# A change to a kernel

A Trainium2 kernel in Tile for eight cores. Each change is traced through the code before it is run; then its result is given, and at the end why.

## The inputs

From the reference program:

~~~python
D_MODEL = 1024
BATCH = 1
SEQ = 256
DEPTH = 1
D_MIX = D_MODEL
CONV_WIDTH = D_MIX // 2
CONV_GROUPS = 8
CONV_K = 3
GLA_WIDTH = D_MIX - CONV_WIDTH
GLA_HEADS = 4
GLA_DV = GLA_WIDTH // GLA_HEADS
GLA_DK = GLA_DV // 2
GLA_RANK = 16
GLA_NORMALIZER = 16.0
GLA_CHUNK = 64
N_EXPERTS = 32
TOP_K = 4
D_FF = D_MODEL
SWIGLU_LIMIT = 7.0
SWIGLU_ALPHA = 1.702
MOE_BLOCK = 256
RMS_EPS = 1e-5
D_IN = 3 * CONV_WIDTH + 2 * GLA_HEADS * GLA_DK + 2 * GLA_WIDTH + GLA_RANK
kernel_name = "hybrid_conv_gla_moe_block"
_drawn_inputs = setup_float32
def setup_float32(seed: int = 0) -> dict:
    key = jax.random.key(0)
    ks = jax.random.split(key, 17)
    f32 = jnp.float32
    def nrm(k, shape, scale):
        return jax.random.normal(k, shape, f32) * scale
    return {
        "x": nrm(ks[0], (BATCH, SEQ, D_MODEL), 1.0),
        "norm_mix_g": 1.0 + nrm(ks[1], (DEPTH, D_MODEL), 0.02),
        "w_in": nrm(ks[2], (DEPTH, D_MODEL, D_IN), D_MODEL ** -0.5),
        "conv_w": nrm(ks[3], (DEPTH, CONV_K, CONV_WIDTH), CONV_K ** -0.5),
        "w_gk_up": nrm(ks[4], (DEPTH, GLA_RANK, GLA_HEADS * GLA_DK), GLA_RANK ** -0.5),
        "b_gk_up": nrm(ks[5], (DEPTH, GLA_HEADS * GLA_DK), 0.1),
        "gla_norm_g": 1.0 + nrm(ks[6], (DEPTH, GLA_DV), 0.02),
        "w_out": nrm(ks[7], (DEPTH, D_MIX, D_MODEL), D_MIX ** -0.5),
        "norm_ffn_g": 1.0 + nrm(ks[8], (DEPTH, D_MODEL), 0.02),
        "w_router": nrm(ks[9], (DEPTH, D_MODEL, N_EXPERTS), D_MODEL ** -0.5),
        "b_router": nrm(ks[10], (DEPTH, N_EXPERTS), 0.01),
        "w_gate_up": nrm(ks[11], (DEPTH, N_EXPERTS, D_MODEL, 2 * D_FF), D_MODEL ** -0.5),
        "b_gate_up": nrm(ks[12], (DEPTH, N_EXPERTS, 2 * D_FF), 0.02),
        "w_down": nrm(ks[13], (DEPTH, N_EXPERTS, D_FF, D_MODEL), D_FF ** -0.5),
        "b_down": nrm(ks[14], (DEPTH, N_EXPERTS, D_MODEL), 0.02),
        "norm_final_g": 1.0 + nrm(ks[15], (D_MODEL,), 0.02),
    }
def setup_float32(seed=0):
    import zlib
    import numpy as np
    out = dict(_drawn_inputs(seed))
    spreads = {}
    factors = {'gla_norm_g': 3.248,
     'b_router': 2.917,
     'b_gate_up': 6.225,
     'b_down': 7.204,
     'norm_final_g': 2.868}
    for name, (base, spread) in spreads.items():
        noise = np.random.default_rng([zlib.crc32(name.encode()), seed]).standard_normal(out[name].shape)
        drawn = base * np.exp(spread * noise) if base else spread * noise
        out[name] = jnp.asarray(drawn.astype(out[name].dtype))
    for name, factor in factors.items():
        out[name] = (out[name] * factor).astype(out[name].dtype)
    return out
def setup_inputs():
    return {k: jnp.asarray(v).astype(jnp.bfloat16) for k, v in setup_float32(0).items()}
~~~

## The kernel

This version passes the check below. Lines that stand in the diff are not repeated here, as marked.

~~~python
# ... lines 1 to 5 stand in the diff
ALU = mybir.AluOpType
ACT = mybir.ActivationFunctionType
AX = mybir.AxisListType
EPS = 1e-5
GROUPS = [list(range(8))]
C = 64
def input_shard_spec():
    r8 = ("core_a", "core_b", "hbm")
    return {
        "conv_w": (None, None, r8),
        "w_gk_up": (None, None, ("core_a", "core_b")),
        "b_gk_up": (None, ("core_a", "core_b")),
        "gla_norm_g": (None, "hbm"),
        "w_gate_up": (None, r8, None, None),
        "b_gate_up": (None, r8, None),
        "w_down": (None, r8, None, None),
        "b_down": (None, r8, None),
    }
def kernel(tc, ins, outs):
# ... lines 25 to 30 stand in the diff
    x_d = ins["x"][0]
    out_d = outs[0][0]
    def dep(a, b):
        tc.add_manual_dep(a.ins, b.ins.name, mybir.DependencyInfo(mybir.DependencyClass.Sync, mybir.DependencyReason.DATA), reason="pace")
    def order(a, b):
        tc.add_manual_dep(a.ins, b.ins.name, mybir.DependencyInfo(mybir.DependencyClass.NoSync, mybir.DependencyReason.DATA), reason="order")
    with tc.sbuf_pool(name="sb", bufs=1) as sb, tc.sbuf_pool(name="wgu", bufs=7) as wgup, \
         tc.sbuf_pool(name="wk", bufs=2) as wk, tc.psum_pool(name="ps", bufs=8) as psp:
        def T(name, shape, dt=F32, tag=None):
# ... lines 40 to 70 stand in the diff
        xown = T("xown", [32, 1024], BF)
# ... lines 72 to 88 stand in the diff
            d = nc.sync.dma_start(out=out, in_=in_)
            if len(stream) >= 3:
                dep(d, stream[-3])
            stream.append(d)
        for e in range(4):
            src = ins["w_gate_up"][0, e].rearrange("(a p) c -> p a c", p=128)
            hv = []
            for h in range(2):
                t = wgup.tile([128, 4, 2048], BF, name="wt", tag="wt")
                for dt in range(4):
                    wload(t[:, dt, :], src[:, 4 * h + dt, :])
                hv.append(t)
            wgu.append(hv)
        for c in range(4):
            t = wgup.tile([128, 4, 8, 256], BF, name="wt", tag="wt")
            for e in range(4):
# ... lines 105 to 122 stand in the diff
        mc16 = T("mc16", [128, 128])
        G.tensor_scalar(mc16[:], mc[:], 1.0 / 16, None, ALU.mult)
        ms16 = T("ms16", [128, 128])
        G.affine_select(out=ms16[:], in_=ones_f[:], pattern=[[-1, 128]], compare_op=ALU.is_gt, fill=0.0, base=0, channel_multiplier=1)
# ... lines 127 to 133 stand in the diff
        io_s = T("io_s", [128, C])
        G.iota(io_s[:], pattern=[[1, C]], base=0, channel_multiplier=0, allow_small_or_imprecise_dtypes=True)
        ek_f = T("ek_f", [128, 16])
        V.tensor_reduce(ek_f[:], ident_f[:].rearrange("k (r m) -> k m r", r=8), axis=AX.X, op=ALU.add)
        ej = T("ej", [128, 2, 32], BF)
# ... lines 139 to 178 stand in the diff
                PE.matmul(p[0:m, :], wi[:, dt, c0:c0 + m], hT[:, dt, :], start=dt == 0, stop=dt == 7)
            return p
# ... lines 181 to 187 stand in the diff
        for j in range(2):
            PE.matmul(gg_ps[:, j, :], gkl[0:17, j * 128:(j + 1) * 128], wup[:], start=True, stop=True)
        la_a = T("la_a", [128, 2, 64])
        S.activation(la_a[:], gg_ps[:], ACT.Abs)
        la_m = T("la_m", [128, 2, 64])
        V.tensor_scalar(la_m[:], gg_ps[:], 0.0, None, ALU.min)
        S.activation(la_a[:], la_a[:], ACT.Exp, scale=-1.0)
        S.activation(la_a[:], la_a[:], ACT.Ln, bias=1.0)
        la = T("la", [128, 2, 128])
# ... lines 197 to 252 stand in the diff
            intra.append(PE.matmul(o_ps[:, j * 128:(j + 1) * 128], vt[:, j, :], sT[:, j, :], start=j == 0, stop=False, skip_group_check=True))
# ... lines 254 to 288 stand in the diff
                p = ps([128, 512])
# ... lines 290 to 296 stand in the diff
                cc.wait_inc(sem, inc, acquire=[dst])
            def ag(dst, src, sem):
                inc = cc.remote_dma_broadcast_einops(dst, src, remote_sem=sem, repeat="R (j p) f -> S (R p) j f", sizes={"j": 2})
                cc.wait_inc(sem, inc, acquire=[dst])
            a2a(rx[:], px[:], cc.sems[0])
            x1 = T("x1", [32, 1024])
            ss2 = T("ss2", [32, 2])
            for h in range(2):
                p = ps([32, 512])
                cs = slice(h * 512, (h + 1) * 512)
                PE.matmul(p[:], ident[0:32, 0:32], xown[:, cs], start=True, stop=False)
                for j in range(2):
                    PE.matmul(p[:], ej[:, j, :], rx[:, j, cs], start=False, stop=j == 1)
                S.activation(junk[0:32, cs], p[:], ACT.Square, accum_out=ss2[:, h:h + 1])
                V.tensor_copy(x1[:, cs], p[:])
            r2 = T("r2", [32, 1])
            V.tensor_tensor(r2[:], ss2[:, 0:1], ss2[:, 1:2], ALU.add)
            V.tensor_scalar(r2[:], r2[:], 1.0 / 1024, EPS, ALU.mult, ALU.add)
            G.tensor_tensor(r2[:], r2[:], mhalf[:], ALU.pow)
            hx = T("hx", [32, 1056], BF)
            wrg = T("wrg", [128, 8, 32])
            for dt in range(8):
                G.tensor_scalar(wrg[:, dt, :], wr_b[:, dt, :], vecT[:, 8 + dt:9 + dt], None, ALU.mult)
            x1t_ps = ps([128, 8, 32])
            for dt in range(8):
                PE.transpose(x1t_ps[:, dt, :], x1[:, dt * 128:(dt + 1) * 128], ident_f[0:32, 0:32])
            x1t = T("x1t", [128, 8, 32])
            S.copy(x1t[:], x1t_ps[:])
            V.scalar_tensor_tensor(hx[:, 0:1024], x1[:], r2[:], gffb[:], ALU.mult, ALU.mult)
            lg_ps = ps([32, 32])
            for dt in range(8):
                PE.matmul(lg_ps[:], x1t[:, dt, :], wrg[:, dt, :], start=dt == 0, stop=dt == 7)
            lg = T("lg", [32, 32])
            V.scalar_tensor_tensor(lg[:], lg_ps[:], r2[:], brb[:], ALU.mult, ALU.add)
            mx, mi = T("mx", [32, 8]), T("mi", [32, 8], U32)
            V.max(mx[:], lg[:])
            V.max_index(mi[:], mx[:], lg[:])
            mif = T("mif", [32, 4])
            V.tensor_copy(mif[:], mi[:, 0:4])
            nm = T("nm", [32, 1])
            V.tensor_scalar(nm[:], mx[:, 0:1], -1.0, None, ALU.mult)
            ex, es = T("ex", [32, 4]), T("es", [32, 1])
            S.activation(ex[:], mx[:, 0:4], ACT.Exp, bias=nm[:], accum_out=es[:])
            V.reciprocal(es[:], es[:])
            V.tensor_scalar(ex[:], ex[:], es[:], None, ALU.mult)
            eq = T("eq", [32, 4, 32])
            V.tensor_tensor(eq[:], io_s[0:32, 0:32].unsqueeze(1).to_broadcast([32, 4, 32]), mif[:].unsqueeze(2).to_broadcast([32, 4, 32]), ALU.is_equal)
            V.tensor_tensor(eq[:], eq[:], ex[:].unsqueeze(2).to_broadcast([32, 4, 32]), ALU.mult)
            gsum = T("gsum", [32, 32])
            V.tensor_reduce(gsum[:], eq[:].rearrange("p k e -> p e k"), axis=AX.X, op=ALU.add)
            V.tensor_copy(hx[:, 1024:1056], gsum[:])
            ag(hall[:], hx[:], cc.sems[1])
            gf = T("gf", [128, 2, 4])
            V.tensor_copy(gf[:], hall[:, :, bass.ds(1024 + 4 * pid_v, 4)])
            mk = T("mk", [128, 2, 4], BF)
# ... lines 352 to 358 stand in the diff
            V.tensor_tensor(po[:], po[:], pos_ps[:], ALU.add)
            sel = T("sel", [128, 2, 4, C], BF)
            selg = T("selg", [128, 2, 4, C], BF)
            for j in range(2):
# ... lines 363 to 376 stand in the diff
                for j in range(2):
                    PE.transpose(p[:, st, j * 128:(j + 1) * 128], selg[:, j, 2 * st:2 * st + 2].rearrange("p e s -> p (e s)"), ident[:])
            V.tensor_copy(selT[:], p[:])
# ... lines 380 to 385 stand in the diff
                    PE.matmul(o, bgu[:, ft * 128:(ft + 1) * 128], ind[:, e, :], start=ft % 8 == 0, stop=False, skip_group_check=True)
# ... lines 387 to 393 stand in the diff
                V.tensor_scalar(um, up[:], 7.0, -7.0, ALU.min, ALU.max)
                V.scalar_tensor_tensor(um, um, 1.0, gm, ALU.add, ALU.mult)
# ... lines 396 to 402 stand in the diff
                do = wk.tile([128, 2, 256], BF, name="do")
                for st in range(2):
                    p = ps([128, 256])
                    for h in range(2):
                        e = 2 * st + h
                        o = p[64 * h:64 * h + 64, :]
                        PE.matmul(o, ind[:, e, :], bd[:, cs], start=True, stop=False, skip_group_check=True)
                        for ft in range(8):
                            PE.matmul(o, acts[:, e, ft, :], wd[c][:, e, ft, :], start=False, stop=ft == 7, skip_group_check=True)
                    (V.tensor_copy if st else S.copy)(do[:, st, :], p[:])
                py = wk.tile([128, 2, 256], BF, name="py")
                for j in range(2):
                    p = ps([128, 256])
                    for st in range(2):
                        PE.matmul(p[:], selT[:, st, j * 128:(j + 1) * 128], do[:, st, :], start=st == 0, stop=st == 1)
# ... lines 418 to 432 stand in the diff
~~~

## The check

Each version is built for the chip and then run in the instruction-level simulator with its race detector on. The run must end, and the outputs must be finite and agree with the reference within bounds. A version can fail by a data race, a semaphore race, a deadlock, NaN or inf, wrong values, a read of memory that it has not written, or a refusal by the build. The simulator fills memory that was never written with NaN and refuses most reads of bytes that still belong to an earlier tile. Tile gives a tile its slot at its first write; tiles of one tag take their slots in the order in which the code first writes them, while other ready work may be reordered; a deadlock over slots is found when the kernel is built.

## Change 1, to the kernel above

~~~diff
--- before.py
+++ after.py
@@ -1,5 +1,6 @@
 from concourse import mybir
 import concourse.bass as bass
+FH = mybir.dt.float16
 BF = mybir.dt.bfloat16
 F32 = mybir.dt.float32
 U32 = mybir.dt.uint32
@@ -25,6 +26,7 @@
     nc = tc.nc
     V, S, PE, G = nc.vector, nc.scalar, nc.tensor, nc.gpsimd
     pid = nc.sync.partition_id()
+    pid_a = nc.scalar.partition_id()
     pid_v = nc.vector.partition_id()
     head = pid // 2
     other = pid + 1 - 2 * (pid % 2)
@@ -40,31 +42,45 @@
             return sb.tile(shape, dt, name=name, tag=tag or name)
         def ps(shape, dt=F32):
             return psp.tile(shape, dt, name="ps", tag="ps")
+        S.preload_act_table_set("natural_log_exp_and_others")
+        ones_b = T("ones_b", [128, 512], BF)
+        V.memset(ones_b[:], 1.0)
+        ones_f = T("ones_f", [128, 128])
+        G.memset(ones_f[:], 1.0)
+        ident_f = T("ident_f", [128, 128])
+        G.affine_select(out=ident_f[:], in_=ones_f[:], pattern=[[-1, 128]], compare_op=ALU.is_equal, fill=0.0, base=0, channel_multiplier=1)
+        identh = T("identh", [128, 128], FH)
+        V.tensor_copy(identh[:], ident_f[:])
+        ident = T("ident", [128, 128], BF)
+        V.tensor_copy(ident[:], ident_f[:])
+        epst = T("epst", [128, 1])
+        V.memset(epst[:], EPS)
         x_sb = T("x_sb", [128, 2, 1024], BF, "s0")
-        for j in range(2):
-            nc.sync.dma_start(out=x_sb[:, j, :], in_=x_d[j * 128:(j + 1) * 128, :])
-        vec = T("vec", [32, 128], BF)
-        V.memset(vec[:], 0.0)
-        S.dma_start(out=vec[0:8, :], in_=ins["norm_mix_g"][0].rearrange("(a p) -> a p", p=128))
-        S.dma_start(out=vec[8:16, :], in_=ins["norm_ffn_g"][0].rearrange("(a p) -> a p", p=128))
-        S.dma_start(out=vec[16:19, 0:64], in_=ins["conv_w"][0])
-        S.dma_start(out=vec[19:20, 64:128], in_=ins["gla_norm_g"][:, :])
-        wup_b = T("wup_b", [17, 64], BF)
-        S.dma_start(out=wup_b[0:16, :], in_=ins["w_gk_up"][0])
-        S.dma_start(out=wup_b[16:17, :], in_=ins["b_gk_up"][:, :])
+        vecA = T("vecA", [8, 128], BF)
+        nc.sync.dma_start(out=x_sb[:, 0, :], in_=x_d[0:128, :])
+        S.dma_start(out=x_sb[:, 1, :], in_=x_d[128:256, :])
+        S.dma_start(out=vecA[:], in_=ins["norm_mix_g"][0].rearrange("(a p) -> a p", p=128))
         wi = T("wi", [128, 8, 528], BF, "s2")
         wv = ins["w_in"][0].rearrange("(a p) c -> p a c", p=128)
-        def ldw(dst, n, off):
-            return nc.sync.dma_start(out=wi[:, :, dst:dst + n], in_=wv[:, :, bass.ds(off, n)])
-        nc.sync.dma_start(out=wi[:, :, 512:528], in_=wv[:, :, 3072:3088])
-        ldw(192, 64, 1792 + 64 * head)
-        ldw(64, 64, 1536 + 64 * head)
-        ldw(256, 64, 2048 + 64 * other)
-        ldw(320, 64, 2048 + 64 * pid)
-        ldw(448, 64, 2560 + 64 * pid)
-        ldw(0, 64, 64 * pid)
-        ldw(384, 64, 1024 + 64 * pid)
-        ldw(128, 64, 512 + 64 * pid)
+        def ldw(eng, dst, n, off):
+            return eng.dma_start(out=wi[:, :, dst:dst + n], in_=wv[:, :, off if isinstance(off, slice) else bass.ds(off, n)])
+        ldw(S, 512, 16, slice(3072, 3088))
+        ldw(nc.sync, 192, 64, 1792 + 64 * head)
+        ldw(nc.sync, 256, 64, 2048 + 64 * other)
+        ldw(nc.sync, 320, 64, 2048 + 64 * pid)
+        ldw(S, 64, 64, 1536 + 64 * (pid_a // 2))
+        ldw(S, 0, 64, 64 * pid_a)
+        ldw(nc.sync, 128, 64, 512 + 64 * pid)
+        ldw(nc.sync, 384, 64, 1024 + 64 * pid)
+        ldw(nc.sync, 448, 64, 2560 + 64 * pid)
+        wup_b = T("wup_b", [17, 64], BF)
+        G.dma_start(out=wup_b[0:16, :], in_=ins["w_gk_up"][0])
+        G.dma_start(out=wup_b[16:17, :], in_=ins["b_gk_up"][:, :])
+        vecB = T("vecB", [32, 128], BF)
+        G.memset(vecB[:], 0.0)
+        G.dma_start(out=vecB[0:8, :], in_=ins["norm_ffn_g"][0].rearrange("(a p) -> a p", p=128))
+        G.dma_start(out=vecB[16:19, 0:64], in_=ins["conv_w"][0])
+        G.dma_start(out=vecB[19:20, 64:128], in_=ins["gla_norm_g"][:, :])
         wo = T("wo", [128, 1024], BF)
         nc.sync.dma_start(out=wo[0:64, :], in_=ins["w_out"][0][bass.ds(64 * pid, 64), :])
         nc.sync.dma_start(out=wo[64:128, :], in_=ins["w_out"][0][bass.ds(512 + 64 * pid, 64), :])
@@ -72,17 +88,17 @@
         nc.sync.dma_start(out=xown[0:16, :], in_=x_d[bass.ds(16 * pid, 16), :])
         nc.sync.dma_start(out=xown[16:32, :], in_=x_d[bass.ds(128 + 16 * pid, 16), :])
         wr_b = T("wr_b", [128, 8, 32], BF)
-        S.dma_start(out=wr_b[:], in_=ins["w_router"][0].rearrange("(a p) c -> p a c", p=128))
+        nc.sync.dma_start(out=wr_b[:], in_=ins["w_router"][0].rearrange("(a p) c -> p a c", p=128))
         brb = T("brb", [32, 32], BF)
-        S.dma_start(out=brb[:], in_=ins["b_router"][:, :].to_broadcast([32, 32]))
         gffb = T("gffb", [32, 1024], BF, "s4")
-        S.dma_start(out=gffb[:], in_=ins["norm_ffn_g"][:, :].to_broadcast([32, 1024]))
         bgu = T("bgu", [128, 2048], BF)
         G.memset(bgu[:], 0.0)
-        S.dma_start(out=bgu[0:4, :], in_=ins["b_gate_up"][0])
         bd = T("bd", [128, 1024], BF)
         G.memset(bd[:], 0.0)
-        S.dma_start(out=bd[0:4, :], in_=ins["b_down"][0])
+        G.dma_start(out=brb[:], in_=ins["b_router"][:, :].to_broadcast([32, 32]))
+        G.dma_start(out=gffb[:], in_=ins["norm_ffn_g"][:, :].to_broadcast([32, 1024]))
+        G.dma_start(out=bgu[0:4, :], in_=ins["b_gate_up"][0])
+        G.dma_start(out=bd[0:4, :], in_=ins["b_down"][0])
         wgu, wd = [], []
         stream = []
         def wload(out, in_):
@@ -105,18 +121,8 @@
                 src = ins["w_down"][0, e].rearrange("(a p) c -> p a c", p=128)
                 wload(t[:, e], src[:, :, c * 256:(c + 1) * 256])
             wd.append(t)
-        ones_f = T("ones_f", [128, 128])
-        V.memset(ones_f[:], 1.0)
-        ones_b = T("ones_b", [128, 128], BF)
-        V.memset(ones_b[:], 1.0)
         mhalf = T("mhalf", [32, 1])
         V.memset(mhalf[:], -0.5)
-        epst = T("epst", [128, 1])
-        V.memset(epst[:], EPS)
-        ident_f = T("ident_f", [128, 128])
-        G.affine_select(out=ident_f[:], in_=ones_f[:], pattern=[[-1, 128]], compare_op=ALU.is_equal, fill=0.0, base=0, channel_multiplier=1)
-        ident = T("ident", [128, 128], BF)
-        V.tensor_copy(ident[:], ident_f[:])
         mc = T("mc", [128, 128])
         G.affine_select(out=mc[:], in_=ones_f[:], pattern=[[1, 128]], compare_op=ALU.is_ge, fill=0.0, base=0, channel_multiplier=-1)
         G.memset(mc[0:64, 64:128], 0.0)
@@ -127,7 +133,7 @@
         G.memset(ms16[64:128, 0:64], 0.0)
         G.tensor_scalar(ms16[:], ms16[:], 1.0 / 16, None, ALU.mult)
         lp = T("lp", [128, 128], BF)
-        G.affine_select(out=lp[:], in_=ones_b[:], pattern=[[1, 128]], compare_op=ALU.is_gt, fill=0.0, base=0, channel_multiplier=-1)
+        G.affine_select(out=lp[:], in_=ones_b[:, 0:128], pattern=[[1, 128]], compare_op=ALU.is_gt, fill=0.0, base=0, channel_multiplier=-1)
         ind = T("ind", [128, 4, C], BF)
         G.memset(ind[:], 1.0)
         G.affine_select(out=ind[:], in_=ind[:], pattern=[[-1, 4], [0, C]], compare_op=ALU.is_equal, fill=0.0, base=0, channel_multiplier=1)
@@ -139,40 +145,50 @@
         G.memset(ej[:], 0.0)
         for j in range(2):
             V.tensor_copy(ej[:, j, 16 * j:16 * j + 16], ek_f[:])
+        def warm(n, after=None):
+            t = ps([128, 512])
+            for _ in range(n):
+                m = PE.matmul(t[:], ones_b[:, 0:128], ones_b[:], start=True, stop=True)
+                if after is not None:
+                    order(m, after)
+                after = m
+            return after
+        wm = warm(20)
         ss = T("ss", [128, 2])
         junk = T("junk", [128, 1024], BF)
         junk2 = T("junk2", [128, 1024], BF, "s3")
         S.activation(junk[:], x_sb[:, 0, :], ACT.Square, accum_out=ss[:, 0:1])
         V.scalar_tensor_tensor(junk2[:], x_sb[:, 1, :], 1.0, x_sb[:, 1, :], ALU.mult, ALU.mult, accum_out=ss[:, 1:2])
         rstd = T("rstd", [128, 2])
+        xn = T("xn", [128, 2, 1024], FH, "s1b")
         S.activation(rstd[:], ss[:], ACT.Ln, scale=1.0 / 1024, bias=epst[:])
         S.activation(rstd[:], rstd[:], ACT.Exp, scale=-0.5)
-        rb_ps = ps([128, 256])
-        diag = T("diag", [128, 2, 128])
-        for j in range(2):
-            V.tensor_scalar(diag[:, j, :], ident_f[:], rstd[:, j:j + 1], None, ALU.mult)
-            PE.matmul(rb_ps[:, j * 128:(j + 1) * 128], ones_f[:], diag[:, j, :], start=True, stop=True)
-        rb = T("rb", [128, 256])
-        S.copy(rb[:], rb_ps[:])
+        for j in range(2):
+            V.tensor_scalar(xn[:, j, :], x_sb[:, j, :], rstd[:, j:j + 1], None, ALU.mult)
+        va_ps = ps([128, 8], BF)
+        PE.transpose(va_ps[:], vecA[:], ident[0:8, 0:8])
+        gmix = T("gmix", [128, 8])
+        V.tensor_copy(gmix[:], va_ps[:])
+        hT = T("hT", [128, 8, 256], FH, "s1")
+        last = None
+        for q in range(4):
+            xt_ps = ps([128, 2, 256], FH)
+            for k in range(2):
+                dt = 2 * q + k
+                for j in range(2):
+                    last = PE.transpose(xt_ps[:, k, j * 128:(j + 1) * 128], xn[:, j, dt * 128:(dt + 1) * 128], identh[:])
+                if k == 0:
+                    V.tensor_scalar(hT[:, dt, :], xt_ps[:, k, :], gmix[:, dt:dt + 1], None, ALU.mult)
+                else:
+                    S.activation(hT[:, dt, :], xt_ps[:, k, :], ACT.Copy, scale=gmix[:, dt:dt + 1])
         vec_ps = ps([128, 32], BF)
-        PE.transpose(vec_ps[:], vec[:], ident[0:32, 0:32])
+        PE.transpose(vec_ps[:], vecB[:], ident[0:32, 0:32])
         vecT = T("vecT", [128, 32])
         V.tensor_copy(vecT[:], vec_ps[:])
         mxw = T("mxw", [128, 12, 256], F32, "mx")
         mxn = iter(range(12))
         def M():
             return mxw[:, next(mxn), :]
-        hT = T("hT", [128, 8, 256], BF, "s1")
-        for half in range(2):
-            xt_ps = ps([128, 4, 256], BF)
-            for q in range(4):
-                dt = half * 4 + q
-                for j in range(2):
-                    PE.transpose(xt_ps[:, q, j * 128:(j + 1) * 128], x_sb[:, j, dt * 128:(dt + 1) * 128], ident[:])
-                if half == 0:
-                    V.tensor_scalar(hT[:, dt, :], xt_ps[:, q, :], vecT[:, dt:dt + 1], None, ALU.mult)
-                else:
-                    S.activation(hT[:, dt, :], xt_ps[:, q, :], ACT.Copy, scale=vecT[:, dt:dt + 1])
         def proj(c0, m):
             p = ps([128, 256])
             for dt in range(8):
@@ -181,7 +197,7 @@
         gk_ps = proj(512, 16)
         gkl = T("gkl", [32, 256])
         V.memset(gkl[:], 1.0)
-        V.tensor_tensor(gkl[0:16, :], gk_ps[0:16, :], rb[0:16, :], ALU.mult)
+        V.tensor_copy(gkl[0:16, :], gk_ps[0:16, :])
         wup = T("wup", [17, 64])
         V.tensor_copy(wup[:], wup_b[:])
         gg_ps = ps([128, 2, 64])
@@ -197,56 +213,52 @@
         G.memset(la[:], 0.0)
         V.tensor_tensor(la[:, :, 64:128], la_m[:], la_a[:], ALU.subtract)
         kt = T("kt", [128, 2, 64])
-        vt = T("vt", [128, 2, 128], BF)
+        vt = T("vt", [128, 2, 128])
         for j in range(2):
             p = ps([128, 192])
             for dt in range(8):
                 PE.matmul(p[:], hT[:, dt, j * 128:(j + 1) * 128], wi[:, dt, 192:384], start=dt == 0, stop=dt == 7)
-            S.activation(kt[:, j, :], p[:, 0:64], ACT.Copy, scale=rstd[:, j:j + 1])
-            S.activation(vt[:, j, :], p[:, 64:192], ACT.Copy, scale=rstd[:, j:j + 1])
-        e1, e2, e3 = M(), M(), M()
-        for c0, e in ((0, e1), (128, e2), (384, e3)):
-            p = proj(c0, 128)
-            V.tensor_tensor(e, p[:], rb[:], ALU.mult)
+            S.copy(kt[:, j, :], p[:, 0:64])
+            V.tensor_copy(vt[:, j, :], p[:, 64:192])
         bT_ps = ps([128, 256])
         br_ps = ps([128, 2, 64])
         for j in range(2):
             PE.matmul(bT_ps[:, j * 128:(j + 1) * 128], la[:, j, :], mc16[:], start=True, stop=True)
             PE.matmul(br_ps[:, j, :], ms16[:], la[:, j, 64:128], start=True, stop=True)
         eb, enb, er = M(), M(), T("er", [128, 2, 64])
+        S.activation(er[:], br_ps[:], ACT.Exp)
         S.activation(eb, bT_ps[:], ACT.Exp)
         S.activation(enb, bT_ps[:], ACT.Exp, scale=-1.0)
-        S.activation(er[:], br_ps[:], ACT.Exp)
-        qd, kd = T("qd", [128, 256], BF), T("kd", [128, 256], BF)
-        G.memset(qd[:], 0.0)
-        G.memset(kd[:], 0.0)
-        V.scalar_tensor_tensor(qd[64:128, :], e1[64:128, :], 0.125, eb[64:128, :], ALU.mult, ALU.mult)
-        V.tensor_tensor(kd[64:128, :], e2[64:128, :], enb[64:128, :], ALU.mult)
-        kx = T("kx", [128, 2, 2, 128], BF)
+        kx = T("kx", [128, 2, 2, 128])
         G.memset(kx[:], 0.0)
         for c in range(2):
             r = slice(64 * c, 64 * c + 64)
-            V.tensor_tensor(kx[r, :, c, 64:128], kt[r], er[r], ALU.mult)
-        sT = T("sT", [128, 2, 128], BF)
+            G.tensor_tensor(kx[r, :, c, 64:128], kt[r], er[r], ALU.mult)
+        p1 = proj(0, 128)
+        p2 = proj(128, 128)
+        hi, lo = slice(64, 128), slice(0, 64)
+        qd, kd = T("qd", [128, 256]), T("kd", [128, 256])
+        G.memset(qd[:], 0.0)
+        G.memset(kd[:], 0.0)
+        V.scalar_tensor_tensor(qd[hi, :], p1[hi, :], 0.125, eb[hi, :], ALU.mult, ALU.mult)
+        V.tensor_tensor(kd[hi, :], p2[hi, :], enb[hi, :], ALU.mult)
+        kv_ps = [ps([128, 128]) for _ in range(3)]
+        for n in range(3):
+            PE.matmul(kv_ps[n][:], kx[:, n // 2, n % 2, :], vt[:, n // 2, :], start=True, stop=True)
+        sT = T("sT", [128, 2, 128])
         for j in range(2):
             p = ps([128, 128])
             cs = slice(j * 128, (j + 1) * 128)
             PE.matmul(p[:], kd[:, cs], qd[:, cs], start=True, stop=True)
             V.tensor_tensor(sT[:, j, :], p[:], mc[:], ALU.mult)
-        st_f = None
-        st_b = []
+        st = []
         for n in range(3):
-            p = ps([128, 128])
-            PE.matmul(p[:], kx[:, n // 2, n % 2, :], vt[:, n // 2, :], start=True, stop=True)
             f = T(f"st_f{n}", [128, 128])
             if n == 0:
-                V.tensor_copy(f[:], p[:])
+                S.copy(f[:], kv_ps[n][:])
             else:
-                V.scalar_tensor_tensor(f[:], st_f[:], eb[:, 64 * n + 63:64 * n + 64], p[:], ALU.mult, ALU.add)
-            b = T(f"st_b{n}", [128, 128], BF)
-            G.tensor_copy(b[:], f[:])
-            st_f = f
-            st_b.append(b)
+                V.scalar_tensor_tensor(f[:], st[-1][:], eb[:, 64 * n + 63:64 * n + 64], kv_ps[n][:], ALU.mult, ALU.add)
+            st.append(f)
         o_ps = ps([128, 256])
         intra = []
         for j in range(2):
@@ -254,35 +266,36 @@
         order(intra[1], intra[0])
         for n in range(1, 4):
             cs = slice(64 * n, 64 * n + 64)
-            order(PE.matmul(o_ps[:, cs], st_b[n - 1][:], qd[:, cs], start=False, stop=True, skip_group_check=True), intra[n // 2])
+            order(PE.matmul(o_ps[:, cs], st[n - 1][:], qd[:, cs], start=False, stop=True, skip_group_check=True), intra[n // 2])
         o2 = T("o2", [128, 256], BF)
         S.activation(o2[:], o_ps[:], ACT.Square)
         so_ps = ps([128, 256])
-        PE.matmul(so_ps[:], ones_b[:], o2[:], start=True, stop=True)
+        PE.matmul(so_ps[:], ones_b[:, 0:128], o2[:], start=True, stop=True)
         ro = M()
-        S.activation(ro, so_ps[:], ACT.Ln, scale=1.0 / 128, bias=epst[:])
-        S.activation(ro, ro, ACT.Exp, scale=-0.5)
-        hi = slice(64, 128)
+        S.activation(ro[hi], so_ps[hi, :], ACT.Ln, scale=1.0 / 128, bias=epst[hi])
+        S.activation(ro[hi], ro[hi], ACT.Exp, scale=-0.5)
+        p3 = proj(384, 128)
         gs, gd = M(), M()
-        S.activation(gd[hi], e3[hi], ACT.Exp, scale=-1.0)
-        V.tensor_scalar(gd[hi], gd[hi], 1.0, None, ALU.add)
-        V.reciprocal(gd[hi], gd[hi])
-        V.scalar_tensor_tensor(gs[hi], e3[hi], vecT[hi, 19:20], gd[hi], ALU.mult, ALU.mult)
-        yT = T("yT", [128, 256], BF)
-        V.tensor_tensor(gs[hi], gs[hi], ro[hi], ALU.mult)
-        V.tensor_tensor(yT[hi], o_ps[hi], gs[hi], ALU.mult)
-        lo = slice(0, 64)
-        uc, cv = T("uc", [64, 258]), M()[0:64, :]
+        V.tensor_scalar(gd[hi], p3[hi, :], -1.0, 80.0, ALU.mult, ALU.min)
+        S.activation(gd[hi], gd[hi], ACT.Exp)
+        S.activation(gd[hi], gd[hi], ACT.Ln, bias=1.0)
+        S.activation(gd[hi], gd[hi], ACT.Exp, scale=-1.0)
+        V.scalar_tensor_tensor(gs[hi], p3[hi, :], vecT[hi, 19:20], gd[hi], ALU.mult, ALU.mult)
+        yT = T("yT", [128, 256], FH)
+        V.tensor_tensor(gs[hi], gs[hi], o_ps[hi, :], ALU.mult)
+        V.tensor_tensor(yT[hi], gs[hi], ro[hi], ALU.mult)
+        uc, cv, ug = T("uc", [64, 258]), M()[0:64, :], M()[0:64, :]
         G.memset(uc[:, 0:2], 0.0)
-        G.tensor_tensor(uc[:, 2:258], e1[lo], e3[lo], ALU.mult)
+        S.copy(ug, p1[lo, :])
+        V.tensor_tensor(uc[:, 2:258], ug, p3[lo, :], ALU.mult)
         G.tensor_scalar(cv, uc[:, 0:256], vecT[lo, 16:17], None, ALU.mult)
         V.scalar_tensor_tensor(cv, uc[:, 1:257], vecT[lo, 17:18], cv, ALU.mult, ALU.add)
         V.scalar_tensor_tensor(cv, uc[:, 2:258], vecT[lo, 18:19], cv, ALU.mult, ALU.add)
-        V.tensor_tensor(yT[lo], cv, e2[lo], ALU.mult)
-        px = T("px", [128, 2, 1024], BF, "s0")
-        rx = T("rx", [128, 2, 1024], BF)
+        V.tensor_tensor(yT[lo], cv, p2[lo, :], ALU.mult)
+        px = T("px", [128, 2, 1024], FH, "s0")
+        rx = T("rx", [128, 2, 1024], FH)
         hall = T("hall", [128, 2, 1056], BF)
-        oall = T("oall", [128, 2, 1024], BF)
+        oall = T("oall", [128, 2, 1026], BF)
         ry = [T(f"ry{c}", [128, 2, 256], BF) for c in range(4)]
         for j in range(2):
             for h in range(2):
@@ -290,7 +303,7 @@
                 cs = slice(h * 512, (h + 1) * 512)
                 PE.matmul(p[:], yT[:, j * 128:(j + 1) * 128], wo[:, cs], start=True, stop=True)
                 (V.tensor_copy if h else S.copy)(px[:, j, cs], p[:])
-        cc_cm = tc.collective(replica_groups=GROUPS, shared_outs=[rx[:], hall[:], oall[:]] + [r[:] for r in ry], sems=7)
+        cc_cm = tc.collective(replica_groups=GROUPS, shared_outs=[rx[:], hall[:], oall[:]] + [r[:] for r in ry], sems=10)
         with cc_cm as cc:
             def a2a(dst, src, sem):
                 inc = cc.remote_dma_broadcast_einops(dst, src, remote_sem=sem, rearrange="R (S p) j f -> S (R p) j f")
@@ -352,7 +365,7 @@
             V.tensor_scalar(mk[:], gf[:], 0.0, None, ALU.is_gt)
             pos_ps = ps([128, 2, 4])
             PE.matmul(pos_ps[:, 0, :], lp[:], mk[:, 0, :], start=True, stop=True)
-            PE.matmul(pos_ps[:, 1, :], ones_b[:], mk[:, 0, :], start=True, stop=False)
+            PE.matmul(pos_ps[:, 1, :], ones_b[:, 0:128], mk[:, 0, :], start=True, stop=False)
             PE.matmul(pos_ps[:, 1, :], lp[:], mk[:, 1, :], start=False, stop=True)
             po = T("po", [128, 2, 4])
             V.tensor_scalar(po[:], mk[:], -1000.0, 1000.0, ALU.mult, ALU.add)
@@ -363,14 +376,7 @@
                 V.tensor_tensor(sel[:, j], po[:, j].unsqueeze(2).to_broadcast([128, 4, C]), io_s[:].unsqueeze(1).to_broadcast([128, 4, C]), ALU.is_equal)
             for j in range(2):
                 G.tensor_tensor(selg[:, j], sel[:, j], gf[:, j].unsqueeze(2).to_broadcast([128, 4, C]), ALU.mult)
-            xg = T("xg", [128, 8, 256], BF, "s0")
-            for q in range(4):
-                p = ps([128, 2, 256])
-                for k in range(2):
-                    dt = 2 * q + k
-                    for j in range(2):
-                        PE.matmul(p[:, k, :], hall[:, j, dt * 128:(dt + 1) * 128], sel[:, j].rearrange("p e s -> p (e s)"), start=j == 0, stop=j == 1)
-                (V.tensor_copy if q % 2 else S.copy)(xg[:, 2 * q:2 * q + 2, :], p[:])
+            xg = T("xg", [128, 4, 8, C], BF, "s0")
             selT = T("selT", [128, 2, 256], BF)
             p = ps([128, 2, 256], BF)
             for st in range(2):
@@ -380,6 +386,11 @@
             mow = T("mow", [128, 2, 3, 8, C], F32, "mx")
             acts = T("acts", [128, 4, 8, C], BF, "s2")
             for e in range(4):
+                p = ps([128, 8, C])
+                for dt in range(8):
+                    for j in range(2):
+                        PE.matmul(p[:, dt, :], hall[:, j, dt * 128:(dt + 1) * 128], sel[:, j, e, :], start=j == 0, stop=j == 1)
+                (V.tensor_copy if e % 2 else S.copy)(xg[:, e], p[:])
                 gp, up = ps([128, 8, C]), ps([128, 8, C])
                 for ft in range(16):
                     o = (gp if ft < 8 else up)[:, ft % 8, :]
@@ -387,7 +398,7 @@
                 for dt in range(8):
                     for ft in range(16):
                         o = (gp if ft < 8 else up)[:, ft % 8, :]
-                        PE.matmul(o, wgu[e][dt // 4][:, dt % 4, ft * 128:(ft + 1) * 128], xg[:, dt, e * C:(e + 1) * C], start=False, stop=dt == 7, skip_group_check=True)
+                        PE.matmul(o, wgu[e][dt // 4][:, dt % 4, ft * 128:(ft + 1) * 128], xg[:, e, dt, :], start=False, stop=dt == 7, skip_group_check=True)
                 gm, sg, um = (mow[:, e % 2, i] for i in range(3))
                 V.tensor_scalar(gm, gp[:], 7.0, None, ALU.min)
                 S.activation(sg, gm, ACT.Sigmoid, scale=1.702)
@@ -396,7 +407,8 @@
                 V.tensor_tensor(acts[:, e], um, sg, ALU.mult)
             gfin = T("gfin", [32, 1024], BF, "s4")
             G.dma_start(out=gfin[:], in_=ins["norm_final_g"][:].unsqueeze(0).to_broadcast([32, 1024]))
-            x2 = T("x2", [32, 1024], F32, "s1")
+            r3 = T("r3", [32, 1])
+            res = T("res", [128, 2, 1024], BF, "s1")
             ss3 = T("ss3", [32, 4])
             for c in range(4):
                 cs = slice(c * 256, (c + 1) * 256)
@@ -418,15 +430,21 @@
                     (V.tensor_copy if j else S.copy)(py[:, j, :], p[:])
                 a2a(ry[c][:], py[:], cc.sems[2 + c])
                 p = ps([32, 256])
+                PE.matmul(p[:], ident_f[0:32, 0:32], x1[:, cs], start=True, stop=False)
                 for j in range(2):
-                    PE.matmul(p[:], ej[:, j, :], ry[c][:, j, :], start=j == 0, stop=j == 1)
-                V.tensor_tensor(x2[:, cs], p[:], x1[:, cs], ALU.add)
-                S.activation(junk[0:32, cs], x2[:, cs], ACT.Square, accum_out=ss3[:, c:c + 1])
-            r3 = T("r3", [32, 1])
-            V.tensor_reduce(r3[:], ss3[:], axis=AX.X, op=ALU.add)
-            V.tensor_scalar(r3[:], r3[:], 1.0 / 1024, EPS, ALU.mult, ALU.add)
-            G.tensor_tensor(r3[:], r3[:], mhalf[:], ALU.pow)
-            of = T("of", [32, 1024], BF, "s3")
-            V.scalar_tensor_tensor(of[:], x2[:], r3[:], gfin[:], ALU.mult, ALU.mult)
-            ag(oall[:], of[:], cc.sems[6])
-        nc.sync.dma_start(out=out_d.rearrange("(j q) d -> q j d", q=128), in_=oall[:])
+                    PE.matmul(p[:], ej[:, j, :], ry[c][:, j, :], start=False, stop=j == 1)
+                S.activation(junk[0:32, cs], p[:], ACT.Square, accum_out=ss3[:, c:c + 1])
+                of = wk.tile([32, 258], BF, name="of")
+                V.tensor_tensor(of[:, 0:256], p[:], gfin[:, cs], ALU.mult)
+                w = 256
+                if c == 2:
+                    V.tensor_reduce(r3[:], ss3[:, 0:3], axis=AX.X, op=ALU.add)
+                    V.tensor_scalar(r3[:], r3[:], 1.0 / 1024, EPS, ALU.mult, ALU.add)
+                if c == 3:
+                    V.scalar_tensor_tensor(r3[:], ss3[:, 3:4], 1.0 / 1024, r3[:], ALU.mult, ALU.add)
+                    G.tensor_tensor(of[:, 256:258].bitcast(F32), r3[:], mhalf[:], ALU.pow)
+                    w = 258
+                ag(oall[:, :, c * 256:c * 256 + w], of[:, 0:w], cc.sems[6 + c])
+        for j in range(2):
+            V.tensor_scalar(res[:, j, :], oall[:, j, 0:1024], oall[:, j, 1024:1026].bitcast(F32), None, ALU.mult)
+            nc.sync.dma_start(out=out_d[j * 128:(j + 1) * 128, :], in_=res[:, j, :])
~~~

### Trace

1. Inventory, in diff order.
 - Header: adds `FH` (float16) and `pid_a`.
 - Setup: table preload; constants moved up; `ones_b` widened to [128, 512]; `identh` added. `vec` [32,128] is split into `vecA` [8,128] and `vecB` [32,128]. `x_sb` and `wi` loads are divided between sync and scalar; small loads go to gpsimd.
 - Norm: `warm(20)`; `xn` (FH, tag "s1b") carries `rstd`, so `diag` and `rb` disappear; `gmix` from `vecA`; `hT` becomes FH; `vecT` now comes from `vecB`.
 - GLA: `vt`, `kx`, `qd`, `kd`, `sT`, `st` become F32; `p1`, `p2`, `p3` stay in PSUM.
 - Exchange: `px`, `rx` FH; `oall` [128,2,1026]; sems 7 to 10.
 - Experts: `xg` is [128,4,8,C], built per expert.
 - Tail: per-chunk `of` [32,258] and `ag`, final scaling into `res` (tag "s1").

2. `wi` loads. Destinations are 512:528, 192, 256, 320, 64, 0, 128, 384 and 448, each 64 wide after the first, so 0:528 is covered once. The offsets match the removed calls; `pid_a // 2` replaces `head` on the scalar queue. The column bytes are all written.

3. Does dropping `rb` lose the row scale? `xn[:, j, :]` multiplies `x_sb` by `rstd[:, j:j+1]` before the transposes, so every `proj` result is already scaled. `gkl[0:16]` is a plain copy, row 16 stays 1.0 for the bias, and `kt`, `vt` are plain copies. `e1`, `e2`, `e3` become `p1`, `p2`, `p3` with the same columns 0, 128, 384. The scale is accounted for.

4. Transposes: `xt_ps` is FH like `xn` and `identh`, 2*256*2 = 1024 bytes, within a 2 KiB bank, even runs. q=0 makes dt 0 and 1; q=3 makes 6 and 7. `va_ps` [128,8] from `vecA` [8,128] with `ident[0:8, 0:8]`; `gmix` column dt holds norm_mix rows. These shapes fit.

5. `vecT` consumers, since its layout moved. Old rows: 0:8 norm_mix, 8:16 norm_ffn, 16:19 conv, 19 gla norm. New `vecB`: `G.memset(vecB[:], 0.0)`, then `vecB[0:8, :]` gets `norm_ffn_g`, `vecB[16:19, 0:64]` conv, `vecB[19:20, 64:128]` gla norm. Columns 16 to 19 still suit `cv` and `gs`. Is the norm_ffn reader moved from columns 8:16 to 0:8? The printed line is `G.tensor_scalar(wrg[:, dt, :], wr_b[:, dt, :], vecT[:, 8 + dt:9 + dt], None, ALU.mult)`. It lies between the hunk ending at the `a2a` definition and the hunk at `mk`, and no hunk alters it. For dt=0 it reads column 8, for dt=7 column 15. `vecB` rows 8 to 15 hold only the memset zeros, and the transpose puts those zeros in columns 8 to 15.

6. Consequence. `wrg` is 0 for all dt, so `lg_ps` is 0 and `lg = 0 * r2 + brb`. Every token has logits equal to `b_router`. All 256 tokens pick the same four experts with the same weights. The sum over `sel` slots spans C = 64 per expert, so 192 tokens' picks per chosen expert match no slot in `io_s` and are dropped. Nothing here becomes NaN: zeros are written bytes, softmax of the biases is finite. Does anything earlier mask it? `gffb` scales `hx` separately and does not enter the logits. The routing is wrong for nearly all tokens.

7. PSUM slots: eight banks under one tag. Around GLA the order is `bT_ps`, `br_ps`, `p1`, `p2`, three `kv_ps`, two score tiles, `o_ps`, `so_ps`, `p3`. The first seven plus one score tile make eight; `br_ps` and `bT_ps` free after the three `Exp` reads, which need no later tile. The `kv_ps` free with the `st` chain, needing only `eb`. `p2`, `o_ps`, `p3` linger together, well below eight. No cycle.

8. Operands. `V` instructions on PSUM each have one PSUM tensor: `qd` (`p1`, `eb`), `uc` (`ug`, `p3`), `yT[lo]` (`cv`, `p2`), `gs` (`gs`, `o_ps`). The Trainium skill's PSUM page allows one PSUM tensor input per VectorE instruction and none on GpSimd; the moved `G.tensor_tensor` for `kx` reads `kt` and `er`, both SBUF. F32 matmul pairs match: `kx`/`vt`, `kd`/`qd`, `vt`/`sT`, `st`/`qd`, `ident_f`/`x1`. FH meets BF in `wi`/`hT`, `yT`/`wo`, `ej`/`rx`; both are 2-byte, and the Trainium skill does not say that the pair is refused.

9. `M()` calls: `eb`, `enb`, `ro`, `gs`, `gd`, `cv`, `ug`, seven of twelve. The sigmoid's first `Exp`, with the input capped at 80, stays finite.

10. Tail. `cc.sems[6 + c]` spans 6 to 9 with sems=10. Chunk c=0 writes `oall` columns 0:256, c=2 512:768, c=3 768:1026. `of[:, 256:258]` starts at byte 512; `oall[:, 1, 1024]` at 2052 + 2048 = 4100, a multiple of 4, as the SBUF page's alignment rule wants for F32. `r3` at c=2 sums three chunks with EPS, at c=3 adds the fourth. `wk` gives `of` two slots; chunk 2 reuses chunk 0's as `py` does. `res` takes "s1" after `hT` is done. Each position is written before `res` reads it.

11. `xg[:, e, dt, :]` is written as [128,8,C] and read in the same order. SBUF growth is a few KiB against removals of `diag`, `rb`, `st_b`; the total cannot be formed from the printed lines.

12. Weighing: the only fault found is the stale `vecT[:, 8 + dt:9 + dt]`, certain on every schedule and finite. The mixed FH/BF matmuls and the table preload call remain a small build risk. The forecast is that the run ends with finite outputs that miss the reference, because the router weights are multiplied by zero.

Verdict before the run: it gives wrong values (chance of passing: 3 in 100).

### Result

The version was refused by the build.

~~~text
ValueError: Not enough space for pool "wgu" with 112 kb per partition, max_allocated=0 in MemoryType.SB. There was 110.8125 kb per partition left
Pool allocated at kernel.py:47
~~~

## Trying a fix

The message says `wgu` needs 112 KB per partition (seven 16 KB `wt` slots) and 110.8125 KB remain. Counted over printed tiles, `sb` holds about 97 KB, so `wk` seems unplaced yet. The change adds 4096 bytes for `xn` under its own tag "s1b", about 3 KB for F32 `vt`, `kx`, `qd`, `kd`, `sT`, and 1088 for `of` in `wk`; removing `diag`, `rb` and `st_b` returns 2816. A repair must free 1216 bytes for `wgu`, and likely 6400 with `wk`. `xn` and `junk2` die before `mxw` and `hT` are written; `qd` and `kd` die before `sel` and `selg`. Sharing these slots frees 8192 bytes and keeps every dtype. Step 5's stale `vecT` columns, hidden behind this refusal, must be moved to 0:8 too.

~~~diff
--- before.py
+++ after.py
@@ -157,9 +157,9 @@
         ss = T("ss", [128, 2])
         junk = T("junk", [128, 1024], BF)
-        junk2 = T("junk2", [128, 1024], BF, "s3")
+        junk2 = T("junk2", [128, 1024], BF, "s1")
         S.activation(junk[:], x_sb[:, 0, :], ACT.Square, accum_out=ss[:, 0:1])
         V.scalar_tensor_tensor(junk2[:], x_sb[:, 1, :], 1.0, x_sb[:, 1, :], ALU.mult, ALU.mult, accum_out=ss[:, 1:2])
         rstd = T("rstd", [128, 2])
-        xn = T("xn", [128, 2, 1024], FH, "s1b")
+        xn = T("xn", [128, 2, 1024], FH, "mx")
         S.activation(rstd[:], ss[:], ACT.Ln, scale=1.0 / 1024, bias=epst[:])
         S.activation(rstd[:], rstd[:], ACT.Exp, scale=-0.5)
@@ -330,5 +330,5 @@
             wrg = T("wrg", [128, 8, 32])
             for dt in range(8):
-                G.tensor_scalar(wrg[:, dt, :], wr_b[:, dt, :], vecT[:, 8 + dt:9 + dt], None, ALU.mult)
+                G.tensor_scalar(wrg[:, dt, :], wr_b[:, dt, :], vecT[:, dt:dt + 1], None, ALU.mult)
             x1t_ps = ps([128, 8, 32])
             for dt in range(8):
@@ -371,6 +371,6 @@
             V.tensor_scalar(po[:], mk[:], -1000.0, 1000.0, ALU.mult, ALU.add)
             V.tensor_tensor(po[:], po[:], pos_ps[:], ALU.add)
-            sel = T("sel", [128, 2, 4, C], BF)
-            selg = T("selg", [128, 2, 4, C], BF)
+            sel = T("sel", [128, 2, 4, C], BF, "qd")
+            selg = T("selg", [128, 2, 4, C], BF, "kd")
             for j in range(2):
                 V.tensor_tensor(sel[:, j], po[:, j].unsqueeze(2).to_broadcast([128, 4, C]), io_s[:].unsqueeze(1).to_broadcast([128, 4, C]), ALU.is_equal)
~~~

The 8192 bytes freed exceed the estimated 6400 for both pools, leaving about 1.75 KB. No shared slot grows, and each later tile is first written after its predecessor's last reader, on which it already depends through data, so no slot cycle should arise. The router again reads `norm_ffn_g`. Remaining risks are the byte count, mixed FH and BF matmuls, and the bitcast column carried by the last gather; the odds are favourable. Chance of passing: 77 in 100.

The patched version produced NaN or inf.

~~~text
concourse.bass_interp.WorkerFailure: Worker process crashed during simulation: 4 (exit code 1)
Worker 4 raised bass_rust.NonfiniteError: of_1511 has 1 nan elements, 0.012112403100775194%
~~~

### A second try, on top of the first

The space fault is gone: the build passed and the simulator ran. The first cause and patch held, and another fault they hid now shows. The message counts 1 NaN in `of` on worker 4; 0.0121 percent is 1 of 32 * 258 elements. In chunk 3, `of[:, 256:258].bitcast(F32)` receives the fp32 `pow`, but `of` and `oall` are BF. Read as BF, the low 16 mantissa bits become a number; about 1 in 128 such patterns has all exponent bits set and a nonzero fraction. A true NaN in `r3` would need bad sums, which would likely spoil many elements. The repair tried sends real BF numbers yet keeps precision: `r3` rounded to BF plus its BF residue, added into an F32 scalar after the gather. Both bitcasts, the only printed ones, go.

~~~diff
--- before.py
+++ after.py
@@ -443,8 +443,12 @@
                 if c == 3:
                     V.scalar_tensor_tensor(r3[:], ss3[:, 3:4], 1.0 / 1024, r3[:], ALU.mult, ALU.add)
-                    G.tensor_tensor(of[:, 256:258].bitcast(F32), r3[:], mhalf[:], ALU.pow)
+                    G.tensor_tensor(r3[:], r3[:], mhalf[:], ALU.pow)
+                    V.tensor_copy(of[:, 256:257], r3[:])
+                    V.tensor_tensor(of[:, 257:258], r3[:], of[:, 256:257], ALU.subtract)
                     w = 258
                 ag(oall[:, :, c * 256:c * 256 + w], of[:, 0:w], cc.sems[6 + c])
-        for j in range(2):
-            V.tensor_scalar(res[:, j, :], oall[:, j, 0:1024], oall[:, j, 1024:1026].bitcast(F32), None, ALU.mult)
+        rsum = T("rsum", [128, 2])
+        for j in range(2):
+            V.tensor_tensor(rsum[:, j:j + 1], oall[:, j, 1024:1025], oall[:, j, 1025:1026], ALU.add)
+            V.tensor_scalar(res[:, j, :], oall[:, j, 0:1024], rsum[:, j:j + 1], None, ALU.mult)
             nc.sync.dma_start(out=out_d[j * 128:(j + 1) * 128, :], in_=res[:, j, :])
~~~

Both extra columns now hold finite BF numbers, whose sum keeps about 16 bits of the scale, well beyond the BF output. The gather keeps its width of 258 columns and its count. `rsum` costs about 32 bytes of roughly 1.75 KB spare. Every core ran up to the NaN with no reported race, though the last gather and the final comparison remain unseen. Wrong values or a race there are the remaining risk, and passing is likely. Chance of passing: 85 in 100.

The patched version passed the check.

The result confirms that everything now fits and that no NaN or wrong value is left; it was not run on a chip. The column repair and each shared tag were not tested alone. The first try cures the refusal and the router fault. The second only meets the check's demand for finite numbers: the bitcast halves are carried as bytes and read again as fp32, so their bf16 reading would not harm the result on a chip. It gives up the single-word fp32 carrier and keeps about 16 bits of the scale. "about 1 in 128 such patterns" should be about 1 in 258. "Every core ran up to the NaN" is unsupported: only worker 4 is named.

## Why change 1 failed

The rule is that all SBUF pools share one budget per partition, about 208 KiB by the Trainium skill's SBUF page. Besides the additions that the first cause lists, `ones_b` takes 768 bytes more, and `identh`, `vecA`, `gmix` and padded `oall` take 576. The net in `sb` is 5696 bytes. The passing kernel was protected by needing that much less there, and 1088 bytes less in `wk`.

The second rule concerns the check: a value that a gather like this one carries must be finite when it is read in the dtype of the access. The low half of an fp32 word is not a meaningful bf16 number, so whether it reads as NaN depends on the data. The earlier kernel sent only values computed as bf16 through `of` and `oall`, with no bitcast.

On a chip. The build refuses this version, so no program exists and nothing reaches a chip.

The trace in hindsight. Step 11 went wrong: "the total cannot be formed from the printed lines". The marked gaps stand in the diff, so every `T(...)` shape is printed and the padded sum can be formed. The step weighed growth "against removals of `diag`, `rb`, `st_b`" with no count beyond "a few KiB" and did not name `xn`, the largest addition. It did not ask how little room the passing kernel had: 116.375 KiB beside `sb`, of which `wgu` and `wk` took 116.

Steps 5 and 6 found a real fault in the router columns. Its wrong values were never run, because the build stopped first and the first try mended it, so the ranking in step 12 failed.

Step 10 tested `of[:, 256:258]` and its counterpart in `oall` for alignment alone. It did not ask what the two halves of the fp32 word are when read as bf16, and the forecast of finite outputs missed the NaN that the first patched version showed.

To carry over. When a change gives a tile a new tag or makes a tile larger, add up every tag's padded bytes with all pools against the usable SBUF before weighing any fault that appears only at run time. Where a bitcast stores fp32 bits in a bf16 tile, ask also whether any access reads the halves as bf16 under a check that wants finite numbers.
